# A change to a kernel

A Trainium2 kernel in Tile. Each change is traced through the code before it is run; then its result is given, and at the end why.

## The inputs

From the reference program:

~~~python
D_MODEL = 1024
BATCH = 1
SEQ = 512
DEPTH = 2
S5_WIDTH = D_MODEL // 2
S5_GROUP = 16
S5_GROUPS = S5_WIDTH // S5_GROUP
S5_STATE = 64
DT_MIN = 1e-3
DT_MAX = 1e-1
SB_WIDTH = D_MODEL - S5_WIDTH
SB_HEAD_DIM = 64
SB_HEADS = SB_WIDTH // SB_HEAD_DIM
SB_BLOCK = 128
EVEN_IN = S5_WIDTH + 3 * SB_WIDTH
CONV_WIDTH = D_MODEL
CONV_SIZE = 31
FFN_HIDDEN = 4 * D_MODEL
N_EVEN = (DEPTH + 1) // 2
N_ODD = DEPTH // 2
DEEPNORM_ALPHA = (2 * DEPTH) ** 0.25
DEEPNORM_BETA = (8 * DEPTH) ** -0.25
LN_EPS = 1e-5
kernel_name = "s5_stickbreak_conformer_deepnorm_hybrid"
~~~

The reference program's inputs, by name, type and shape:

~~~text
x: float32 [1, 512, 1024]
ln1_g: float32 [2, 1024]
ln1_b: float32 [2, 1024]
ln2_g: float32 [2, 1024]
ln2_b: float32 [2, 1024]
ffn_w1: float32 [2, 1024, 4096]
ffn_b1: float32 [2, 4096]
ffn_w2: float32 [2, 4096, 1024]
ffn_b2: float32 [2, 1024]
mix_w_in: float32 [1, 1024, 2048]
mix_b_in: float32 [1, 2048]
s5_lambda_re: float32 [1, 32, 64]
s5_lambda_im: float32 [1, 32, 64]
s5_log_dt: float32 [1, 32]
s5_b_re: float32 [1, 32, 64, 16]
s5_b_im: float32 [1, 32, 64, 16]
s5_c_re: float32 [1, 32, 16, 64]
s5_c_im: float32 [1, 32, 16, 64]
s5_d: float32 [1, 512]
s5_w_glu: float32 [1, 512, 1024]
s5_b_glu: float32 [1, 1024]
mix_w_out: float32 [1, 1024, 1024]
mix_b_out: float32 [1, 1024]
conv_w_pw1: float32 [1, 1024, 2048]
conv_b_pw1: float32 [1, 2048]
conv_w_dw: float32 [1, 31, 1024]
conv_b_dw: float32 [1, 1024]
conv_ln_g: float32 [1, 1024]
conv_ln_b: float32 [1, 1024]
conv_w_pw2: float32 [1, 1024, 1024]
conv_b_pw2: float32 [1, 1024]
~~~

## The kernel

This version passes the check below. Parts that the changes do not touch are left out, as marked.

~~~python
import math
from contextlib import ExitStack
import concourse.bass as bass
import concourse.tile as tile
from concourse import mybir
from concourse.masks import make_identity
from concourse._compat import with_exitstack
F32 = mybir.dt.float32
F32R = mybir.dt.float32r
I32 = mybir.dt.int32
AF = mybir.ActivationFunctionType
ALU = mybir.AluOpType
PSUM = bass.MemoryType.PSUM
P = 128
T = 512
H = 256
D = 1024
KT = D // P
ALPHA = 4.0 ** 0.25
EPS = 1e-5
MAGIC = 12582912.0
LOG2E = 1.4426950408889634
LN2HI = 0.693359375
LN2LO = -2.12194440e-4
INV2PI = 0.15915494309189535
C1 = 6.28125
C2 = 0.0019350051879882812
C3 = 3.0199159819e-07
TWOPI = 6.2831850
GELU_C = 0.7978845608028654
GELU_A = 0.044715
CONV = 31
PE_TAPS = ((2, 6, 8, 9, 11, 14, 13, 14), (10, 10, 10, 10, 10, 10, 13, 8))
TAIL = "P60 P70 V60 V70 G61 G71 N0 P71 P61 V61 V71 N1".split()
DBUFS = 6
SPLIT_TILES = 2
FFN_BLOCKS = ((8, 8, 8, 8), (8, 8, 6, 4, 6))
LEAD = 6
TOGETHER = {'fl1': 2}
LN_ON_V = "abcd"
KEEP_FROM = 8
AHEAD = (5, 4)
FJ = 3
BEFORE = (1, 3, 1, 2)
ATT = "sC0 sA0 sB0 sB1 wC0 wB0 sC1 wB1 vB sA1 wA0 wC1 vC wA1 vA"
MIX_BUFS = (3, 4, 1, 4, 3)
WARM = 24
QK_BUFS = (1, 1)
TABLES_FIRST = (0, 1, 2, 3)
ORDER = "q0 s0 y0 s1 y1 a0 rows q1 s2 y2 a1 s3 y3 q2 gelu a2 q3 glu a3".split()
class Weights:
    def __init__(self, tc, ahead):
        self.tc, self.nc, self.ahead = tc, tc.nc, ahead
        self.slots, self.units, self.raw, self.urgent, self.fence, self.hold = [], [], None, True, None, False
        self.done, self.got, self.chunk, self.ready, self.kept = 0, 0, {}, {}, {}
    def add_slots(self, pool, n):
        self.slots += [(pool, len(self.slots) + i) for i in range(n)]
    def fetch(self, i):
        key, src, nk, ncol, off, width = self.units[i]
        if key not in self.chunk:
            self.chunk[key] = self.raw.tile([P, nk, width], F32, tag="raw", name=f"raw{i}", bufs=2)
            self.nc.sync.dma_start(self.chunk[key], src)
    def prep_to(self, n):
        if self.urgent:
            with self.tc.high_priority():
                self._prep(n)
        else:
            self._prep(n)
    def _prep(self, n):
        nc = self.nc
        while self.done < min(n, len(self.units)):
            key, src, nk, ncol, off, width = self.units[self.done]
            if key[0] == "split":
                pool, s = self.slots[self.done % len(self.slots)]
                w = tuple(pool.tile([P, nk, ncol], F32R, tag=f"w{x}{s}", name=f"w{x}{self.done}", bufs=1) for x in ("hi", "lo"))
                for x, d in zip(w, self.kept[key[1]]):
                    nc.gpsimd.dma_start(x, d)
                self.ready[self.done] = w
                self.done += 1
                continue
            self.fetch(self.done)
            raw = self.chunk[key][:, :, off : off + ncol]
            pool, s = self.slots[self.done % len(self.slots)]
            hi = pool.tile([P, nk, ncol], F32R, tag=f"whi{s}", name=f"whi{self.done}", bufs=1)
            lo = pool.tile([P, nk, ncol], F32R, tag=f"wlo{s}", name=f"wlo{self.done}", bufs=1)
            if key[0] == "q":
                i0 = nc.scalar.mul(hi, raw, 0.125).ins
                i1 = nc.vector.scalar_tensor_tensor(lo, raw, 0.125, hi.bitcast(F32), op0=ALU.mult, op1=ALU.subtract).ins
            else:
                i0 = nc.scalar.copy(hi, raw).ins
                i1 = nc.vector.tensor_sub(lo, raw, hi.bitcast(F32)).ins
            if self.fence:
                self.tc.add_manual_dep(i0, self.fence[0], NOSYNC, reason="behind the layer norm")
                self.tc.add_manual_dep(i1, self.fence[1], NOSYNC, reason="behind the layer norm")
            self.ready[self.done] = (hi, lo)
            self.done += 1
    def keep(self, i):
        w = self.next()
        self.kept[i] = tuple(self.tc.dram_tile([P, *w[0].shape[1:]], F32, name=f"kept{x}{i}") for x in "hl")
        for x, d in zip(w, self.kept[i]):
            self.nc.sync.dma_start(d, x.bitcast(F32))
    def first(self):
        self._prep(1)
        self.got += 1
        return self.ready.pop(0)
    def next(self):
        self.prep_to(self.got + 1 + (0 if self.hold else self.ahead))
        r = self.ready.pop(self.got)
        self.got += 1
        return r
def units_of(name, w, k0, nk, cols, width):
    ncol = 1024 // nk
    out = []
    for c in cols:
        base = c // width * width
        src = w[k0 * P : (k0 + nk) * P, base : base + width].rearrange("(k p) n -> p k n", p=P)
        out.append(((name, k0, base), src, nk, ncol, c - base, width))
    return out
SET = {AF.Sin: "trig_and_small", AF.Exp: "natural_log_exp_and_others", AF.Ln: "natural_log_exp_and_others",
       AF.Tanh: "sigmoid_and_others", AF.Sigmoid: "sigmoid_and_others", AF.Silu: "silu_and_others",
       AF.Abs_reciprocal_sqrt: "abs_reciprocal_sqrt_and_small"}
NOSYNC = mybir.DependencyInfo(mybir.DependencyClass.NoSync, mybir.DependencyReason.DATA)
class Act:
    def __init__(self, tc):
        self.tc, self.nc, self.cur, self.load, self.run = tc, tc.nc, None, None, []
    def __call__(self, out, in_, func, **kw):
        want = SET.get(func)
        if want is None:
            return self.nc.scalar.activation(out, in_, func, **kw).ins
        if want != self.cur:
            load = self.nc.scalar.preload_act_table_set(want).ins
            for name in self.run:
                self.tc.add_manual_dep(load, name, NOSYNC, reason="table set")
            self.cur, self.load, self.run = want, load, []
        ins = self.nc.scalar.activation(out, in_, func, **kw).ins
        self.tc.add_manual_dep(ins, self.load.name, NOSYNC, reason="table set")
        self.run.append(ins.name)
@with_exitstack
def kernel_body(ctx: ExitStack, tc: tile.TileContext, a: dict, out: bass.AP):
    nc = tc.nc
    act = Act(tc)
    V, S, G, PE = nc.vector, nc.scalar, nc.gpsimd, nc.tensor
    cst = ctx.enter_context(tc.tile_pool(name="cst", bufs=1))
    pgp = ctx.enter_context(tc.tile_pool(name="pgp", bufs=1))
    def const(shape, name, dt=F32):
        return cst.tile(shape, dt, tag=name, name=name)
    def page(name, dt=F32R):
        return pgp.tile([P, T], dt, tag="pg", name=name, bufs=24)
    X = [const([P, T], f"X{j}") for j in range(KT)]
# ... lines 150 to 170 left out
    PV = const([P, nrow], "PV")
    bq8 = const([P, 4], "bq8")
    PB = const([P, 16], "PB")
    def pv(n, i):
        if n == "mix_b_in":
            return PB[:, i : i + 1]
        return PV[:, vrow[n] + i : vrow[n] + i + 1]
    def split(hi, lo, src):
        i0 = S.copy(hi, src).ins
        i1 = V.tensor_sub(lo, src, hi.bitcast(F32)).ins
        return i0.name, i1.name
    def gemm(ps, w, ksl, xs, c0, c1, start=True, stop=True):
        hi, lo = w
        n = len(xs)
        for k in range(n):
            xh, xl = xs[k]
            for i, (u, v) in enumerate(((hi, xh), (hi, xl), (lo, xh))):
                ins = PE.matmul(ps[:, c0:c1], u[:, k, ksl], v[:, c0:c1], start=start and k == 0 and i == 0,
                                stop=stop and k == n - 1 and i == 2).ins
        return ins
    wpool = ctx.enter_context(tc.tile_pool(name="mw", bufs=1))
    mix = ExitStack()
    mps = mix.enter_context(tc.tile_pool(name="mps", bufs=2, space=PSUM))
    att = mix.enter_context(tc.tile_pool(name="att", bufs=2))
    s5 = mix.enter_context(tc.tile_pool(name="s5", bufs=1))
    w_in, w_glu, w_out = a["mix_w_in"][0], a["s5_w_glu"][0], a["mix_w_out"][0]
    units = units_of("u", w_in, 0, 8, range(0, 512, 128), 128)
    for o in ORDER:
        if o[0] == "q":
            for s in range(1, 4):
                units += units_of("-qkv"[s], w_in, 0, 8, [512 * s + 128 * int(o[1])], 128)
        elif o == "glu":
            for j in range(2):
                units += units_of("glu", w_glu, 0, 4, [256 * j], 256)
                units += units_of("glu", w_glu, 0, 4, [512 + 256 * j], 256)
    units += units_of("mo", w_out, 0, 4, range(0, D, 256), 256)
    def psum(tag, name, bufs):
        return mps.tile([P, T], F32, tag=tag, name=name, bufs=bufs)
    def mm(name):
        return psum("mm", name, MIX_BUFS[0])
    def zz(name):
        return psum("z", name, MIX_BUFS[1])
    def s5ps(name):
        return psum("z", name, MIX_BUFS[1])
    nat = s5.tile([96, P], F32, tag="nat", name="nat")
    V.memset(nat, 0.0)
    brow = s5.tile([16, P], F32, tag="brow", name="brow")
    S.dma_start(nat[0:16, :], a["s5_lambda_re"][0].rearrange("(r g) n -> r (g n)", g=2))
    S.dma_start(nat[16:32, :], a["s5_lambda_im"][0].rearrange("(r g) n -> r (g n)", g=2))
    nsm = s5.tile([96, 34], F32, tag="nsm", name="nsm")
    S.dma_start(nsm[32:48, 0:2], a["s5_log_dt"][0].rearrange("(r g) -> r g", g=2))
    S.dma_start(nsm[64:80, 0:32], a["s5_d"][0].rearrange("(r f) -> r f", f=32))
    S.dma_start(brow, a["mix_b_in"].rearrange("a (r f) -> (a r) f", f=P))
    V.tensor_copy(nat[32:48].rearrange("r (g n) -> r g n", g=2), nsm[32:48, 0:2].unsqueeze(2).broadcast_to([16, 2, 64]))
    V.tensor_copy(nat[64:80].rearrange("r (t f) -> r t f", t=4), nsm[64:80, 0:32].unsqueeze(1).broadcast_to([16, 4, 32]))
    W = Weights(tc, 2)
    W.add_slots(wpool, 3)
    W.raw, W.units = s5, units
    with tc.high_priority():
        W.fetch(0)
    xin = []
    with tc.high_priority():
        for j in range(KT):
            tag, bufs = (("spt", MIX_BUFS[3]), ("wt", MIX_BUFS[4]), ("qh", 1))[(0, 1, 0, 1, 0, 1, 0, 2)[j]]
            xt = att.tile([P, 4, P], F32, tag=tag, name=f"xin{j}", bufs=bufs)
            nc.sync.dma_start(xt, a["x"][0][:, P * j : P * (j + 1)].rearrange("(b p) f -> p b f", p=P))
            xin.append(xt)
    W.fetch(1)
    Braw = s5.tile([P, 2, 16, 16], F32, tag="Braw", name="Braw")
    Craw = [s5.tile([P, 4, P], F32, tag="sp", name=f"Craw{i}", bufs=6) for i in range(2)]
    for i, n in enumerate(("re", "im")):
        nc.sync.dma_start(Braw[:, i], a[f"s5_b_{n}"][0].rearrange("(r g) n q -> (g n) r q", g=2))
        csrc = a[f"s5_c_{n}"][0].rearrange("(i g) p n -> (g p) i n", i=4)
        for h in range(2):
            nc.sync.dma_start(Craw[i][:, :, h * 64 : (h + 1) * 64], csrc)
    warm = psum("av", "warm", MIX_BUFS[2])
    for i in range(WARM):
        ready = PE.transpose(warm[:, :P], ident, ident).ins
    xs, w0, u0 = [], None, mm("u0")
    def u0_part(k, after):
        xh, xl = xs[k]
        for i, (u, v) in enumerate(((w0[0], xh), (w0[0], xl), (w0[1], xh))):
            ins = PE.matmul(u0, u[:, k], v, start=k == 0 and i == 0, stop=k == KT - 1 and i == 2).ins
            tc.add_manual_dep(ins, after, NOSYNC, reason="order of the first products")
            after = ins.name
        return ins
    u0_last = ready
    for j in range(KT):
        ps = (mm if j % 2 else s5ps)(f"xT{j}")
        for b in range(4):
            ins = PE.transpose(ps[:, b * P : (b + 1) * P], xin[j][:, b, :], ident).ins
            if j == 0 or j > 2:
                tc.add_manual_dep(ins, u0_last.name, NOSYNC, reason="order of the first products")
        xh, xl = page(f"x0h{j}"), page(f"x0l{j}")
        with tc.high_priority():
            W.fence = split(xh, xl, ps)
            if j == 0:
                W.fence = None
                w0 = W.first()
        S.copy(X[j], ps)
        xs.append((xh, xl))
        if j > 1:
            u0_last = u0_part(j - 2, ins.name)
        if j == 2:
            parp = zz("parp")
            ins = PE.transpose(parp[:, :96], nat, ident[:96, :96]).ins
            tc.add_manual_dep(ins, u0_last.name, NOSYNC, reason="order of the first products")
            PE.transpose(parp[:, 96:112], brow, ident[:16, :16])
            par = s5.tile([P, 96], F32, tag="par", name="par")
            V.tensor_copy(par, parp[:, :96])
            V.tensor_copy(PB, parp[:, 96:112])
            V.tensor_scalar(bq8, PB[:, 4:8], 0.125, None, op0=ALU.mult)
    for k in (KT - 2, KT - 1):
        u0_last = u0_part(k, u0_last.name)
    W.prep_to(3)
    W.fence = None
    LR, LI, LDT, DD = par[:, 0:16], par[:, 16:32], par[:, 32:48], par[:, 64:80]
    cnt = [0]
    def small(w=16, dt=F32):
        cnt[0] += 1
        return s5.tile([P, w], dt, tag=f"sm{cnt[0]}", name=f"sm{cnt[0]}")
    def ts(o, x, s1, s2, op0, op1):
        V.tensor_scalar(o, x, s1, s2, op0=op0, op1=op1)
        return o
    def tt(o, x, y, op):
        V.tensor_tensor(o, x, y, op=op)
        return o
    def stt(o, x, s, y, op0, op1):
        V.scalar_tensor_tensor(o, x, s, y, op0=op0, op1=op1)
        return o
    def exps(x):
        xc = ts(small(), x, -87.0, 88.0, ALU.max, ALU.min)
        k = ts(small(), xc, LOG2E, MAGIC, ALU.mult, ALU.add)
        ts(k, k, MAGIC, None, ALU.subtract, ALU.bypass)
        r = stt(small(), k, -LN2HI, xc, ALU.mult, ALU.add)
        stt(r, k, -LN2LO, r, ALU.mult, ALU.add)
        s = ts(small(), r, 1.0 / math.factorial(8), None, ALU.mult, ALU.bypass)
        for n in range(7, 0, -1):
            stt(s, s, 1.0 / math.factorial(n), r, ALU.add, ALU.mult)
        ki = ts(small(16, I32), k, 127.0, 8388608.0, ALU.add, ALU.mult)
        p2 = ki.bitcast(F32)
        e = stt(small(), s, 1.0, p2, ALU.add, ALU.mult)
        m = tt(small(), s, p2, ALU.mult)
        em1 = stt(small(), p2, -1.0, m, ALU.add, ALU.add)
        return e, em1
    ts(LR, LR, -1e-4, None, ALU.min, ALU.bypass)
    dt, _ = exps(LDT)
    er, em1 = exps(tt(small(), LR, dt, ALU.mult))
    th = tt(small(), LI, dt, ALU.mult)
    kk = ts(small(), th, INV2PI, MAGIC, ALU.mult, ALU.add)
    ts(kk, kk, MAGIC, None, ALU.subtract, ALU.bypass)
    for c in (C1, C2, C3):
        stt(th, kk, -c, th, ALU.mult, ALU.add)
    sn, cs, ab = small(), small(), small()
    act(sn, th, AF.Sin, scale=0.5)
    act(ab, th, AF.Abs)
    act(cs, ab, AF.Sin, bias=hpi_c, scale=-0.5)
    t1 = tt(small(), er, sn, ALU.mult)
    mi = stt(small(), t1, 2.0, cs, ALU.mult, ALU.mult)
    tt(t1, t1, sn, ALU.mult)
    mr = stt(small(), t1, -2.0, em1, ALU.mult, ALU.add)
    d2, t2 = small(), small()
    tt(d2, LR, LR, ALU.mult)
# ... lines 334 to 342 left out
    tt(t2, mr, LI, ALU.mult)
    tt(ci, ci, t2, ALU.subtract)
    tt(ci, ci, d2, ALU.mult)
    PW = s5.tile([P, 2, 5, 16], F32, tag="PW", name="PW")
    V.memset(PW[:, 0, 0, :], 1.0)
    V.memset(PW[:, 1, 0, :], 0.0)
    ts(PW[:, 0, 1, :], mr, 1.0, None, ALU.add, ALU.bypass)
    V.tensor_copy(PW[:, 1, 1, :], mi)
    def cmul(oR, oI, xR, xI, yR, yI, shape):
        m = [s5.tile(shape, F32, tag=f"cm{len(shape)}{i}", name="cm") for i in range(2)]
        tt(m[0], xR, yR, ALU.mult)
        tt(m[1], xI, yI, ALU.mult)
        oR(m[0], m[1])
        tt(m[0], xR, yI, ALU.mult)
        tt(m[1], xI, yR, ALU.mult)
        oI(m[0], m[1])
    def sub_to(o):
        return lambda x, y: tt(o, x, y, ALU.subtract)
    def add_to(o):
        return lambda x, y: tt(o, x, y, ALU.add)
    for k in (2, 3, 4):
        h = 1 if k < 4 else 2
        cmul(sub_to(PW[:, 0, k, :]), add_to(PW[:, 1, k, :]), PW[:, 0, k - h, :], PW[:, 1, k - h, :],
             PW[:, 0, h, :], PW[:, 1, h, :], [P, 16])
    EE = s5.tile([P, 2, 4, 16], F32, tag="EE", name="EE")
    crb, cib = cr.unsqueeze(1).broadcast_to([P, 4, 16]), ci.unsqueeze(1).broadcast_to([P, 4, 16])
    def rev(o, op):
        def f(x, y):
            for k in range(4):
                tt(o[:, 3 - k, :], x[:, k, :], y[:, k, :], op)
        return f
    cmul(rev(EE[:, 0], ALU.subtract), rev(EE[:, 1], ALU.add), PW[:, 0, 0:4, :], PW[:, 1, 0:4, :], crb, cib, [P, 4, 16])
    r4, u4, uh, ul = small(), small(), small(), small()
    tt(r4, er, er, ALU.mult)
    tt(r4, r4, r4, ALU.mult)
    ts(u4, th, 4.0 * INV2PI, None, ALU.mult, ALU.bypass)
    ts(kk, u4, MAGIC, MAGIC, ALU.add, ALU.subtract)
    tt(u4, u4, kk, ALU.subtract)
    ts(uh, u4, 4096.0, MAGIC, ALU.mult, ALU.add)
    ts(uh, uh, MAGIC, 1.0 / 4096.0, ALU.subtract, ALU.mult)
    tt(ul, u4, uh, ALU.subtract)
    cii = s5.tile([P, P], I32, tag="cii", name="cii")
    G.iota(cii, pattern=[[1, P]], base=0, channel_multiplier=0)
    cix = s5.tile([P, P], F32, tag="cix", name="cix")
    V.tensor_copy(cix, cii)
    def q4(x, q):
        return x[:, 4 * q : 4 * q + 4]
    def spage(name, tag="sp", bufs=6):
        return s5.tile([P, 4, P], F32, tag=tag, name=name, bufs=bufs)
    tabs = []
    def tables(q):
        fa, fb, fr = spage(f"fa{q}"), spage(f"fb{q}"), spage(f"fr{q}")
        for r in range(4):
            k = 4 * q + r
            act(fa[:, r], cix, AF.Copy, scale=uh[:, k : k + 1])
            act(fb[:, r], cix, AF.Copy, scale=ul[:, k : k + 1])
        ts(fr, fa, MAGIC, MAGIC, ALU.add, ALU.subtract)
        V.tensor_tensor(fa, fa, fr, op=ALU.subtract)
        V.tensor_tensor(fa, fa, fb, op=ALU.add)
        ts(fr, fa, MAGIC, MAGIC, ALU.add, ALU.subtract)
        V.tensor_tensor(fa, fa, fr, op=ALU.subtract)
        tc_, ts_ = spage(f"tc{q}", "tabc", 4), spage(f"ts{q}", "tabs", 4)
        act(ts_, fa, AF.Sin, scale=TWOPI)
        act(fb, fa, AF.Abs)
        act(tc_, fb, AF.Sin, bias=hpi_c, scale=-TWOPI)
        tabs.append((tc_, ts_))
    for q in TABLES_FIRST:
        tables(q)
    Gx = s5.tile([P, 2, 4, 4, 2, 16], F32, tag="Gx", name="Gx")
    Cx = s5.tile([P, 2, 4, 5, 2, 16], F32, tag="Cx", name="Cx")
    Tx = s5.tile([P, 4, P], F32, tag="Tx", name="Tx")
    Sx = s5.tile([P, 2, 4, P], F32, tag="Sx", name="Sx")
    for t_ in (Gx, Cx, Tx, Sx):
        G.memset(t_, 0.0)
    U = s5.tile([P, 16, P], F32, tag="U", name="U")
    vv = []
    def halves(o, op, neg=False):
        def f(x, y):
            for h in range(2):
                hp = slice(h * 64, h * 64 + 64)
                dst = o[hp, :, :, h, :]
                if neg:
                    stt(dst, x[hp], -1.0, y[hp], ALU.mult, op)
                else:
                    tt(dst, x[hp], y[hp], op)
        return f
    def s5_states(q):
        bR, bI = (q4(Braw[:, i], q).unsqueeze(2).broadcast_to([P, 4, 4, 16]) for i in range(2))
        eR, eI = (EE[:, i, :, 4 * q : 4 * q + 4].rearrange("p t r -> p r t").unsqueeze(3).broadcast_to([P, 4, 4, 16])
                  for i in range(2))
        cmul(halves(Gx[:, 0], ALU.subtract), halves(Gx[:, 1], ALU.add), eR, eI, bR, bI, [P, 4, 4, 16])
        cR, cI = (q4(Cd[:, i], q).unsqueeze(2).broadcast_to([P, 4, 5, 16]) for i in range(2))
        pR, pI = (PW[:, i, :, 4 * q : 4 * q + 4].rearrange("p t r -> p r t").unsqueeze(3).broadcast_to([P, 4, 5, 16])
                  for i in range(2))
        cmul(halves(Cx[:, 0], ALU.subtract), halves(Cx[:, 1], ALU.subtract, True), pR, pI, cR, cI, [P, 4, 5, 16])
        gt = []
        for i in range(2):
            gp = s5ps(f"gp{q}{i}")
            for r in range(4):
                PE.transpose(gp[:, r * P : (r + 1) * P], Gx[:, i, r].rearrange("p t g q -> p (t g q)"), ident)
            g_ = spage(f"gt{q}{i}", f"gt{i}", 1)
            S.copy(g_, gp.rearrange("p (r c) -> p r c", r=4))
            gt.append(g_)
        tp = s5ps(f"tp{q}")
        for r in range(4):
            for t in range(4):
                for i in range(2):
                    PE.matmul(tp[32 * t : 32 * t + 32, r * P + 32 * t : (r + 1) * P],
                              Gx[:, i, r, 3].rearrange("p g q -> p (g q)"),
                              Cx[:, i, r, 0 : 4 - t].rearrange("p t g q -> p (t g q)"),
                              start=i == 0, stop=i == 1, tile_position=(0, 32 * t))
        tpv = tp.rearrange("p (r c) -> p r c", r=4)
        for t in range(4):
            pp = slice(32 * t, 32 * t + 32)
            S.copy(Tx[pp, :, 32 * t :], tpv[pp, :, 32 * t :])
        co, si = tabs[q]
        vR, vI = s5ps(f"vR{q}"), s5ps(f"vI{q}")
        for r in range(4):
            PE.matmul(vR[:, r * P : (r + 1) * P], gt[0][:, r], U[:, 4 * q + r], start=True, stop=True)
        for r in range(4):
            PE.matmul(vI[:, r * P : (r + 1) * P], gt[1][:, r], U[:, 4 * q + r], start=True, stop=True)
        vRv, vIv = (x.rearrange("p (r c) -> p r c", r=4) for x in (vR, vI))
        m1, m2, m3, m4 = (spage(f"m{k}{q}") for k in range(4))
# ... lines 466 to 469 left out
        tt(m1, m1, m2, ALU.add)
        tt(m3, m3, m4, ALU.subtract)
        dk = spage(f"dk{q}")
        G.affine_select(dk, q4(r4, q).unsqueeze(2).broadcast_to([P, 4, P]), pattern=[[0, 4], [1, P]],
# ... lines 474 to 481 left out
        tt(n2, m2, si, ALU.mult)
        tt(Sx[:, 0, :, 1:], m1[:, :, : P - 1], n1[:, :, : P - 1], ALU.subtract)
        tt(Sx[:, 1, :, 1:], m3[:, :, : P - 1], n2[:, :, : P - 1], ALU.add)
    def s5_outputs(q):
        yp = s5ps(f"yp{q}")
        for r in range(4):
            o = yp[:, r * P : (r + 1) * P]
            PE.matmul(o, Tx[:, r], U[:, 4 * q + r], start=True, stop=False)
            for i in range(2):
                PE.matmul(o, Cx[:, i, r, 1:5].rearrange("p t g q -> p (t g q)"), Sx[:, i, r], start=False, stop=i == 1)
        for r in range(4):
            stt(U[:, 4 * q + r], U[:, 4 * q + r], DD[:, 4 * q + r : 4 * q + r + 1], yp[:, r * P : (r + 1) * P], ALU.mult, ALU.add)
        vv.append(U[:, 4 * q : 4 * q + 4])
    proj_last = []
    Cd = s5.tile([P, 2, 16, 16], F32, tag="Cd", name="Cd")
    def c_states(last):
        with tc.issue_after(last):
            for i in range(2):
                cp = zz(f"cp{i}")
                for b in range(4):
                    PE.transpose(cp[:, b * P : (b + 1) * P], Craw[i][:, b, :], ident)
                cv = cp.rearrange("p (r g q) -> p r g q", g=2, q=16)
                for h in range(2):
                    hp = slice(h * 64, h * 64 + 64)
                    V.tensor_copy(Cd[hp, i], cv[hp, :, h, :])
    def in_proj(tile_i, name):
        w = W.next()
        ps = mm(name)
        proj_last[:] = [gemm(ps, w, slice(0, P), xs, 0, T)]
        return ps, pv("mix_b_in", tile_i)
    Ud = [tc.dram_tile([P, T], F32, name=f"Ud{j}") for j in range(4)]
    for j in range(4):
        ps, b = in_proj(j, f"u{j}") if j else (u0, pv("mix_b_in", 0))
        if j == 1:
            c_states(proj_last[0])
        up = att.tile([P, T], F32, tag="wt", name=f"ue{j}", bufs=MIX_BUFS[4])
        act(up.rearrange("p (t c) -> p c t", t=4), ps.rearrange("p (c t) -> p c t", t=4), AF.Identity, bias=b)
        nc.sync.dma_start(Ud[j], up)
        for t in range(4):
            nc.sync.dma_start(U[32 * t : 32 * t + 32, 4 * j : 4 * j + 4, :],
                              Ud[j].rearrange("(r f) (t c) -> t f r c", r=4, t=4)[t])
    def rows_to_columns():
        rows = s5.tile([P, 2, P], F32, tag="sp", name="rows", bufs=6)
        G.memset(rows, 0.0)
        for n in vecs:
            src = a[n].rearrange("a (r f) -> (a r) f", f=P)
            r0, m = vrow[n], a[n].shape[0] * a[n].shape[1] // P
            done = 0
            while done < m:
                half, at = divmod(r0 + done, P)
                c = min(m - done, P - at)
                nc.sync.dma_start(rows[at : at + c, half, :], src[done : done + c])
                done += c
        pvp = zz("pvp")
        for i in range(2):
            PE.transpose(pvp[:, i * P : (i + 1) * P], rows[:, i, :], ident)
        V.tensor_copy(PV, pvp[:, :nrow])
    def qkv(p):
        r = []
        for s, n in enumerate("qkv"):
            ps, b = in_proj(4 + 4 * s + p, f"{n}{p}")
            if s == 2:
                t_ = att.tile([P, T], F32, tag=n, name=f"{n}{p}")
                act(t_, ps, AF.Identity, bias=b)
            else:
                b = b if s else bq8[:, p : p + 1]
                t_ = tuple(att.tile([P, T], F32R, tag=n + x, name=f"{n}{x}{p}", bufs=QK_BUFS[s]) for x in "hl")
                act(t_[0], ps, AF.Identity, bias=b)
                stt(t_[1], ps, b, t_[0].bitcast(F32), ALU.add, ALU.subtract)
            r.append(t_)
        return r
    cat = [None] * KT
    def attention(p, q_, k_, v_):
        vps = zz(f"vt{p}")
        for b in range(4):
            PE.transpose(vps[:, b * P : (b + 1) * P], v_[:, b * P : (b + 1) * P], ident)
        vt = att.tile([P, 4, P], F32, tag="vt", name=f"vt{p}")
        S.copy(vt, vps.rearrange("p (b c) -> p b c", b=4))
        av = psum("av", f"av{p}", MIX_BUFS[2])
        groups = {}
        for h in range(2):
            groups[f"A{h}"] = ((h, 0, 0),)
            groups[f"B{h}"] = ((h, 1, 0), (h, 3, 384))
            groups[f"C{h}"] = ((h, 2, 0),)
        at = {(h, kb): (g, o) for g, bl in groups.items() for h, kb, o in bl}
        diag = {"A": slice(0, 1), "B": slice(0, 4, 3), "C": slice(0, 1)}
        zs, sps, ws_, summed = {}, {}, {}, [0, 0]
        def mask(x, g):
            x = x.rearrange("p (b c) -> p b c", c=P)[:, diag[g[0]], :]
            return G.affine_select(x, x, pattern=[[0, x.shape[1]], [1, P]], compare_op=ALU.is_gt, fill=0.0,
                                   base=0, channel_multiplier=-1).ins.name
        def scores(g):
            z = zs[g] = zz(f"z{p}{g}")
            for h, kb, o in groups[g]:
                R = slice(64 * h, 64 * h + 64)
                for i, (u, v) in enumerate(((0, 0), (0, 1), (1, 0))):
                    ins = PE.matmul(z[:, o : o + T - P * kb], k_[u][R, P * kb : P * kb + P], q_[v][R, P * kb :],
                                    start=o == 0 and i == 0, stop=i == 2, skip_group_check=True).ins
                    if o or i:
                        tc.add_manual_dep(ins, opened, NOSYNC, reason="the bank's first product")
                    opened = ins.name
            n = H if g[0] == "C" else T
            z = z[:, :n]
            sp = att.tile([P, T], F32, tag="spt", name=f"sp{p}{g}", bufs=MIX_BUFS[3])[:, :n]
            act(sp, z, AF.Abs)
            act(sp, sp, AF.Exp, scale=-1.0)
            act(sp, sp, AF.Ln, bias=1.0)
            stt(sp, z, 0.0, sp, ALU.max, ALU.add)
            mask(sp, g)
            hi = att.tile([P, n], F32R, tag=f"sh{g[0]}", name=f"sh{p}{g}", bufs=1)
            lo = att.tile([P, n], F32R, tag=f"sl{g[0]}", name=f"sl{p}{g}", bufs=1)
            split(hi, lo, sp)
            sps[g] = (hi, lo)
        def weigh(g):
            for h, kb, o in groups[g]:
                for k2 in range(3, kb - 1, -1):
                    g2, o2 = at[h, k2]
                    n = T - P * k2
                    for i in range(2):
                        PE.matmul(zs[g][:, o + P * (k2 - kb) : o + P * (k2 - kb) + n], tri if k2 == kb else negs,
                                  sps[g2][i][:, o2 : o2 + n], start=False, stop=k2 == kb and i == 1, skip_group_check=True)
            n = H if g[0] == "C" else T
            w_ = att.tile([P, T], F32, tag="wt", name=f"w{p}{g}", bufs=MIX_BUFS[4])[:, :n]
            act(w_, zs[g][:, :n], AF.Exp)
            ws_[g] = w_, mask(w_, g)
        def values(c):
            for (_, kb, o), _ in zip(groups[c + "0"], groups[c + "1"]):
                for h in range(2):
                    R = slice(64 * h, 64 * h + 64)
                    summed[h] += 1
                    ins = PE.matmul(av[R, P * kb :], vt[:, kb, R], ws_[f"{c}{h}"][0][:, o : o + T - P * kb],
                                    start=summed[h] == 1, stop=summed[h] == 4, skip_group_check=True).ins
                    tc.add_manual_dep(ins, ws_[f"{c}{1 - h}"][1], NOSYNC, reason="both heads together")
        for x in ATT.split():
            {"s": scores, "w": weigh, "v": values}[x[0]](x[1:])
        ch, cl = page(f"ch{p}"), page(f"cl{p}")
        split(ch, cl, av)
        cat[4 + p] = (ch, cl)
    ys = []
    def gelu():
        Yd = [tc.dram_tile([P, T], F32, name=f"Yd{j}") for j in range(4)]
        for q in range(4):
            g1 = spage(f"g1{q}")
            act(g1, vv[q], AF.Square)
            ts(g1, g1, GELU_A, 1.0, ALU.mult, ALU.add)
            tt(g1, g1, vv[q], ALU.mult)
            act(g1, g1, AF.Tanh, scale=GELU_C)
            stt(g1, g1, 1.0, vv[q], ALU.add, ALU.mult)
            for t in range(4):
                nc.sync.dma_start(Yd[q].rearrange("(r f) (t c) -> t f r c", r=4, t=4)[t], g1[32 * t : 32 * t + 32])
            yf = att.tile([P, T], F32, tag="wt", name=f"yf{q}", bufs=MIX_BUFS[4])
            nc.sync.dma_start(yf, Yd[q])
            yh, yl = page(f"yh{q}"), page(f"yl{q}")
            act(yh, yf, AF.Copy, scale=0.5)
            stt(yl, yf, 0.5, yh.bitcast(F32), ALU.mult, ALU.subtract)
            ys.append((yh, yl))
    def glu():
        for j in range(2):
            wv, wg = W.next(), W.next()
            for i in range(2):
                m, sl = 2 * j + i, slice(i * P, (i + 1) * P)
                pg_, pv_ = mm(f"gg{m}"), mm(f"gv{m}")
                gemm(pg_, wg, sl, ys, 0, T)
                gemm(pv_, wv, sl, ys, 0, T)
                sg = spage(f"sg{m}").rearrange("p r c -> p (r c)")
                act(sg, pg_, AF.Sigmoid, bias=pv("s5_b_glu", 4 + m))
                o = spage(f"go{m}").rearrange("p r c -> p (r c)")
                stt(sg, pv_, pv("s5_b_glu", m), sg, ALU.add, ALU.mult)
                V.tensor_copy(o.rearrange("p (c t) -> p t c", t=4), sg.rearrange("p (t c) -> p t c", t=4))
                ch, cl = page(f"gh{m}"), page(f"gl{m}")
# ... lines 652 to 654 left out
    for o in ORDER:
# ... lines 656 to 667 left out
        elif o == "gelu":
            gelu()
        else:
            glu()
    def accum(nps, xk, name, ncol, first=True, cols=((0, T),), keep=lambda j: ()):
        nj = ncol // P
        ws = []
        for c0, c1 in cols:
            for j in range(KT):
                if len(ws) <= j // nj:
                    ws.append(W.next())
                ps = nps(f"ac{name}{c0}{j}")
                gemm(ps, ws[j // nj], slice((j % nj) * P, (j % nj + 1) * P), xk, c0, c1)
                x = X[j][:, c0:c1]
                if first:
                    stt(x, x, ALPHA, ps[:, c0:c1], ALU.mult, ALU.add)
                else:
                    tt(x, x, ps[:, c0:c1], ALU.add)
                for k in keep(j):
# ... lines 687 to 689 left out
    wp2 = ctx.enter_context(tc.tile_pool(name="w2", bufs=1))
    hid = ctx.enter_context(tc.tile_pool(name="hid", bufs=1))
    nps_ = ctx.enter_context(tc.tile_pool(name="nps", bufs=6, space=PSUM))
    sps_ = ctx.enter_context(tc.tile_pool(name="stp", bufs=2, space=PSUM))
    HALVES = ((0, H), (H, T))
    PAD = CONV - 1
    def nps(name):
        return nps_.tile([P, T], F32, tag="n", name=name)
    def stp(name):
        return sps_.tile([P, T], F32, tag="st", name=name)
    def hpage(name, dt=F32R, w=T):
        return hid.tile([P, PAD + T + 2], dt, tag="hid", name=name, bufs=16)[:, :w]
    def tmp(name, dt=F32):
        return hid.tile([P, T], dt, tag="tmp", name=name, bufs=8)
    def new_x(name):
        return [(page(f"{name}h{j}"), page(f"{name}l{j}")) for j in range(KT)]
# ... lines 706 to 714 left out
    for layer in range(2):
        if layer:
            units += [(("split", i), None, 8, 128, 0, 0) for i in range(24 + LEAD)]
        k0 = 0
        for nb in FFN_BLOCKS[layer]:
            for m in range(k0, k0 + nb, 4):
                units += units_of(f"f1{layer}", a["ffn_w1"][layer], 0, 8, range(max(m, LEAD * layer) * P, min(m + 4, k0 + nb) * P, 128), 256)
                if layer == 0 and m >= KEEP_FROM:
                    keep_at["f", m + 3] = kept[n : n + 2]
                    units += [later[i] for i in kept[n : n + 2]]
                    n += 2
            for j in range(0, KT, 4) if layer == 0 else ():
                units += units_of("f20", a["ffn_w2"][0], k0, nb, range(j * P, (j + 4) * P, 128), 256)
                if k0 + nb < 32:
                    m = 4 if j else 2
                    keep_at["a", k0, j + 3] = kept[n : n + m]
                    units += [later[i] for i in kept[n : n + m]]
                    n += m
            if layer == 0:
                pass
            else:
                for c in (0, 512):
                    for k in range(k0, k0 + nb, 2):
# ... lines 738 to 740 left out
    W.raw, W.urgent, W.ahead = wp2, False, 5
    W.units += units
    class LN:
        def __init__(self, name):
            self.n, self.s = name, {}
        def add(self, j, ys, c0, c1):
            if j == 1:
                self.s[c0] = tmp(f"s{self.n}{c0}")[:, c0:c1]
            if j:
                (V if j == KT - 1 or self.n in LN_ON_V else G).tensor_tensor(self.s[c0], ys[0][:, c0:c1] if j == 1 else self.s[c0], ys[j][:, c0:c1], op=ALU.add)
        def colmean(self, srcs, c0, c1, nm, other):
            last = other() if other else None
            ps = stp(f"{nm}p{self.n}{c0}")[:, c0:c1]
            with tc.issue_after(last) if last else ExitStack():
                for i, src in enumerate(srcs):
                    PE.matmul(ps, ones, src, start=i == 0, stop=i == len(srcs) - 1)
            return ps
        def norm(self, ys, c0, c1, others=(None, None)):
            mu = self.colmean([self.s[c0]], c0, c1, "m", others[0])
            sq = []
            for j, y in enumerate(ys):
                tt(y[:, c0:c1], y[:, c0:c1], mu, ALU.subtract)
                sq.append(tmp(f"sq{self.n}{c0}{j}")[:, c0:c1])
                act(sq[j], y[:, c0:c1], AF.Square)
            for j in range(0, KT, 2):
                tt(sq[j], sq[j], sq[j + 1], ALU.add)
            var = self.colmean(sq[::2], c0, c1, "v", others[1])
            r, t_ = tmp(f"r{self.n}{c0}")[:, c0:c1], tmp(f"t{self.n}{c0}")[:, c0:c1]
            rsqrt(r, t_, var)
            return r
    def rsqrt(r, t_, var):
        act(r, var, AF.Abs_reciprocal_sqrt, bias=eps_c)
        stt(t_, var, EPS, r, ALU.add, ALU.mult)
        tt(t_, t_, r, ALU.mult)
        stt(r, t_, -3.0, r, ALU.add, ALU.mult)
    def ln_to_x(ln, c0, c1, g, b, xs, others):
        r = ln.norm(X, c0, c1, others)
        for j in range(KT):
            y, (xh, xl) = X[j][:, c0:c1], (t_[:, c0:c1] for t_ in xs[j])
            stt(y, y, pv(g[0], g[1] + j), r, ALU.mult, ALU.mult)
            bj = pv(b[0], b[1] + j)
            la = act(xh, y, AF.Identity, bias=bj)
            lv = V.scalar_tensor_tensor(xl, y, bj, xh.bitcast(F32), op0=ALU.add, op1=ALU.subtract).ins
        W.fence = (la.name, lv.name)
    def res_bias(name, b, nxt):
        o = const([P, KT], name)
        stt(o, PV[:, vrow[b[0]] + b[1] : vrow[b[0]] + b[1] + KT], ALPHA,
            PV[:, vrow[nxt[0]] + nxt[1] : vrow[nxt[0]] + nxt[1] + KT], ALU.mult, ALU.add)
        return o
    class Tail:
        def __init__(self, xk, ln, bias):
            self.xk, self.ln, self.bias, self.done = xk, ln, bias, 0
            self.ws = [W.next() for _ in range(len(xk))]
            W.fence = None
        def run(self, n):
            nj = KT // len(self.xk)
            for _ in range(n):
                h, j = divmod(self.done, KT)
                c0, c1 = HALVES[h]
                ps = nps(f"tl{self.ln.n}{c0}{j}")
                last = gemm(ps, self.ws[j // nj], slice((j % nj) * P, (j % nj + 1) * P), self.xk, c0, c1)
                x = X[j][:, c0:c1]
                if self.bias is None:
                    tt(x, ps[:, c0:c1], x, ALU.add)
                else:
                    stt(x, ps[:, c0:c1], self.bias[:, j : j + 1], x, ALU.add, ALU.add)
                self.ln.add(j, X, c0, c1)
                self.done += 1
            return last
    class Lead:
        def __init__(self, n, xs, name):
            self.n, self.xs, self.name, self.held = n, xs, name, []
        def run(self, n):
            for _ in range(n):
                W.hold = True
                self.held.append((W.next(), nps(f"{self.name}{len(self.held)}")))
                W.hold = False
                w, ps = self.held[-1]
                last = gemm(ps, w, slice(0, P), self.xs, *HALVES[0])
            return last
        def finish(self):
            self.run(self.n - len(self.held))
            n, (c0, c1) = TOGETHER.get(self.name, 0), HALVES[1]
            for k, (xh, xl) in enumerate(self.xs):
                for (hi, lo), ps in self.held[:n]:
                    for i, (u, v) in enumerate(((hi, xh), (hi, xl), (lo, xh))):
                        PE.matmul(ps[:, c0:c1], u[:, k, :], v[:, c0:c1], start=k == 0 and i == 0, stop=k == KT - 1 and i == 2)
            for w, ps in self.held[n:]:
                gemm(ps, w, slice(0, P), self.xs, c0, c1)
            W.prep_to(W.got + 2)
            W.fence = None
            return [ps for _, ps in self.held]
    def tail_norm_lead(xk, name, bias, g, b, lead_n, lead_name):
        ln = LN(name)
        t = Tail(xk, ln, bias)
        t.run(KT)
        xs = new_x(f"x{name}")
        lead = Lead(lead_n, xs, lead_name)
        ln_to_x(ln, *HALVES[0], g, b, xs, [lambda n=n: t.run(n) for n in BEFORE[:2]])
        t.run(2 * KT - t.done)
        ln_to_x(ln, *HALVES[1], g, b, xs, [lambda n=n: lead.run(n) for n in BEFORE[2:]])
        return xs, lead.finish()
    def ffn1(layer, bi, k0, nb, xs, fps, first=()):
        hs = []
        for i in range(nb):
# ... lines 846 to 866 left out
    xs, first = tail_norm_lead(cat[4:8], "a", rb[0], ("ln1_g", 0), ("ln1_b", 0), LEAD, "fl0")
    wdw = hid.tile([P, KT, CONV], F32, tag="wdw", name="wdw")
    wdh = hid.tile([P, KT, CONV], F32R, tag="wdh", name="wdh")
    wdl = hid.tile([P, KT, CONV], F32, tag="wdl", name="wdl")
    def taps():
        for f in range(2):
            wn = tmp(f"wn{f}")[:CONV]
            nc.sync.dma_start(wn, a["conv_w_dw"][0][:, f * T : (f + 1) * T])
            ps = stp(f"wd{f}")
            for i in range(4):
                PE.transpose(ps[:, i * 32 : i * 32 + CONV], wn[:, i * P : (i + 1) * P], ident[:CONV, :CONV])
            V.tensor_copy(wdw[:, 4 * f : 4 * f + 4, :], ps[:, :P].rearrange("p (i t) -> p i t", t=32)[:, :, :CONV])
        V.tensor_copy(wdh, wdw)
        V.tensor_sub(wdl, wdw, wdh.bitcast(F32))
# ... lines 881 to 888 left out
    xs, first = tail_norm_lead(hs, "b", rb[1], ("ln2_g", 0), ("ln2_b", 0), 4, "pl")
# ... lines 890 to 905 left out
        hp, hh, hl = hps[j]
# ... lines 907 to 911 left out
    def taps_pe(j, c0=0, c1=T):
        _, hh, hl = hps[j]
        if c0 == 0:
            cps[j] = nps(f"cv{j}")
        n = PE_TAPS[c0 > 0][j]
        for t in range(n):
            dh = hid.tile([P, P], F32R, tag="dh", name=f"dh{j}{t}", bufs=DBUFS)
            dl = hid.tile([P, P], F32R, tag="dl", name=f"dl{j}{t}", bufs=DBUFS)
            act(dh, ident, AF.Copy, scale=wdh.bitcast(F32)[:, j, t : t + 1])
            act(dl, ident, AF.Copy, scale=wdl[:, j, t : t + 1])
            for i, (u, v) in enumerate(((dh, hh), (dh, hl), (dl, hh))):
                PE.matmul(cps[j][:, c0:c1], u, v[:, t + c0 : t + c1], start=t == 0 and i == 0, stop=t == n - 1 and i == 2)
# ... lines 924 to 931 left out
        opened = act(z, hp[:, t + c0 : t + c1], AF.Copy, scale=wdw[:, j, t : t + 1])
# ... lines 933 to 940 left out
    cs_, ws, ps = None, [None] * KT, [None] * KT
# ... lines 942 to 950 left out
        opened = taps_dve(j)
# ... lines 952 to 978 left out
    xs, first = tail_norm_lead(cs_, "d", None, ("ln1_g", 8), ("ln1_b", 8), LEAD, "fl1")
    XT = [None] * KT
    def residual():
        for j in range(KT):
            tt(X[j], xs[j][0].bitcast(F32), xs[j][1].bitcast(F32), ALU.add)
            act(X[j], X[j], AF.Identity, bias=pv("ffn_b2", 8 + j), scale=ALPHA)
        for f in range(2):
            pss = [nps(f"xt{b}{f}") for b in range(4)]
            for b in range(4):
                for i in range(4):
                    PE.transpose(pss[b][:, i * P : (i + 1) * P], X[4 * f + i][:, b * P : (b + 1) * P], ident)
            for b in range(4):
                XT[2 * b + f] = X[4 * f + b]
                S.copy(X[4 * f + b], pss[b])
    def ffn2_tok(ps, hs, b, ws, f):
        nk = len(hs)
        for k in range(nk):
            hh, hl = (t_[:, b * P : (b + 1) * P] for t_ in hs[k])
            wh, wl = (t_[:, k % 2, :] for t_ in ws[k // 2])
            for i, (u, v) in enumerate(((hh, wh), (hl, wh), (hh, wl))):
                PE.matmul(ps, u, v, start=k == 0 and i == 0, stop=k == nk - 1 and i == 2)
# ... lines 1000 to 1024 left out
    for t_ in gb[:2]:
        act(t_, t_, AF.Copy, scale=-0.5)
    ws = [[W.next() for _ in range(nb // 2)] for _ in range(2)]
    moments = {}
    def block(b):
        st = hid.tile([P, 2, 6], F32, tag="bst", name=f"bst{b}", bufs=2)
        mv = hid.tile([P, 4], F32, tag="bmv", name=f"bmv{b}", bufs=2)
        for f in range(2):
            ps = nps(f"h{b}{f}")
            ffn2_tok(ps, hs, b, ws[f], f)
            tt(XT[2 * b + f], XT[2 * b + f], ps, ALU.add)
            V.bn_stats(st[:, f, :], XT[2 * b + f])
        V.bn_aggr(mv[:, 0:2], st)
        rsqrt(mv[:, 2:3], mv[:, 3:4], mv[:, 1:2])
        moments[b] = mv
    def finish(b):
        mv = moments[b]
        ys = [XT[2 * b + f] for f in range(2)]
        for f, y in enumerate(ys):
            stt(y, y, mv[:, 0:1], gb[f], ALU.subtract, ALU.mult)
        for f, y in enumerate(ys):
            stt(y, y, mv[:, 2:3], gb[2 + f], ALU.mult, ALU.add)
            nc.sync.dma_start(out[0][b * P : (b + 1) * P, T * f : T * (f + 1)], y)
# ... lines 1048 to 1052 left out
_INS = ["x", "ln1_g", "ln1_b", "ln2_g", "ln2_b", "ffn_w1", "ffn_b1", "ffn_w2", "ffn_b2", "mix_w_in", "mix_b_in",
# ... lines 1054 to 1056 left out
def kernel(**inputs):
# ... lines 1058 to 1064 left out
    for name in _INS:
        v = _np.ascontiguousarray(inputs[name])
        arrays[f"in_{name}_dram"] = v
        args[name] = nc.dram_tensor(f"in_{name}_dram", v.shape, _mybir.dt.from_np(v.dtype), kind="ExternalInput").ap()
    o = nc.dram_tensor("out_0_dram", (1, 512, 1024), _mybir.dt.float32, kind="ExternalOutput").ap()
# ... lines 1070 to 1074 left out
~~~

## The check

Each version is built for the chip and then run in the instruction-level simulator with its race detector on. The run must end, and the outputs must be finite and agree with the reference within bounds. A version can fail by a data race, a semaphore race, a deadlock, NaN or inf, wrong values, a read of memory that it has not written, or a refusal by the build. The simulator fills memory that was never written with NaN and refuses most reads of bytes that still belong to an earlier tile. Tile gives a tile its slot at its first write; tiles of one tag take their slots in the order in which the code first writes them, while other ready work may be reordered; a deadlock over slots is found when the kernel is built.

## Change 1, to the kernel above

~~~diff
--- before.py
+++ after.py
@@ -42,10 +42,11 @@
 AHEAD = (5, 4)
 FJ = 3
 BEFORE = (1, 3, 1, 2)
-ATT = "sC0 sA0 sB0 sB1 wC0 wB0 sC1 wB1 vB sA1 wA0 wC1 vC wA1 vA"
-MIX_BUFS = (3, 4, 1, 4, 3)
+ATT = "sC sB wC0 wC1 vC wB0 sA wB1 vB wA0 wA1 vA"
+MIX_BUFS = (3, 4, 1, 3, 3)
 WARM = 24
 QK_BUFS = (1, 1)
+SP_BUFS = {"A": 1, "B": 2, "C": 2}
 TABLES_FIRST = (0, 1, 2, 3)
 ORDER = "q0 s0 y0 s1 y1 a0 rows q1 s2 y2 a1 s3 y3 q2 gelu a2 q3 glu a3".split()
 class Weights:
@@ -231,7 +232,7 @@
     xin = []
     with tc.high_priority():
         for j in range(KT):
-            tag, bufs = (("spt", MIX_BUFS[3]), ("wt", MIX_BUFS[4]), ("qh", 1))[(0, 1, 0, 1, 0, 1, 0, 2)[j]]
+            tag, bufs = (("spt", MIX_BUFS[3]), ("wt", MIX_BUFS[4]), ("q", 1))[(0, 1, 0, 1, 0, 1, 0, 2)[j]]
             xt = att.tile([P, 4, P], F32, tag=tag, name=f"xin{j}", bufs=bufs)
             nc.sync.dma_start(xt, a["x"][0][:, P * j : P * (j + 1)].rearrange("(b p) f -> p b f", p=P))
             xin.append(xt)
@@ -540,14 +541,8 @@
         r = []
         for s, n in enumerate("qkv"):
             ps, b = in_proj(4 + 4 * s + p, f"{n}{p}")
-            if s == 2:
-                t_ = att.tile([P, T], F32, tag=n, name=f"{n}{p}")
-                act(t_, ps, AF.Identity, bias=b)
-            else:
-                b = b if s else bq8[:, p : p + 1]
-                t_ = tuple(att.tile([P, T], F32R, tag=n + x, name=f"{n}{x}{p}", bufs=QK_BUFS[s]) for x in "hl")
-                act(t_[0], ps, AF.Identity, bias=b)
-                stt(t_[1], ps, b, t_[0].bitcast(F32), ALU.add, ALU.subtract)
+            t_ = att.tile([P, T], F32, tag=n, name=f"{n}{p}", bufs=2 if s == 2 else QK_BUFS[s])
+            act(t_, ps, AF.Identity, bias=b if s else bq8[:, p : p + 1])
             r.append(t_)
         return r
     cat = [None] * KT
@@ -570,26 +565,31 @@
             x = x.rearrange("p (b c) -> p b c", c=P)[:, diag[g[0]], :]
             return G.affine_select(x, x, pattern=[[0, x.shape[1]], [1, P]], compare_op=ALU.is_gt, fill=0.0,
                                    base=0, channel_multiplier=-1).ins.name
-        def scores(g):
-            z = zs[g] = zz(f"z{p}{g}")
-            for h, kb, o in groups[g]:
-                R = slice(64 * h, 64 * h + 64)
-                for i, (u, v) in enumerate(((0, 0), (0, 1), (1, 0))):
-                    ins = PE.matmul(z[:, o : o + T - P * kb], k_[u][R, P * kb : P * kb + P], q_[v][R, P * kb :],
-                                    start=o == 0 and i == 0, stop=i == 2, skip_group_check=True).ins
-                    if o or i:
-                        tc.add_manual_dep(ins, opened, NOSYNC, reason="the bank's first product")
-                    opened = ins.name
+        def scores(c):
+            for h in range(2):
+                zs[f"{c}{h}"] = zz(f"z{p}{c}{h}")
+            before = None
+            for pair in zip(groups[c + "0"], groups[c + "1"]):
+                for h, kb, o in pair:
+                    R = slice(64 * h, 64 * h + 64)
+                    ins = PE.matmul(zs[f"{c}{h}"][:, o : o + T - P * kb], k_[R, P * kb : P * kb + P], q_[R, P * kb :],
+                                    start=o == 0, stop=True, skip_group_check=True).ins
+                    if before:
+                        tc.add_manual_dep(ins, before, NOSYNC, reason="both heads in turn")
+                    before = ins.name
+            for h in range(2):
+                softened(f"{c}{h}")
+        def softened(g):
             n = H if g[0] == "C" else T
-            z = z[:, :n]
+            z = zs[g][:, :n]
             sp = att.tile([P, T], F32, tag="spt", name=f"sp{p}{g}", bufs=MIX_BUFS[3])[:, :n]
             act(sp, z, AF.Abs)
             act(sp, sp, AF.Exp, scale=-1.0)
             act(sp, sp, AF.Ln, bias=1.0)
             stt(sp, z, 0.0, sp, ALU.max, ALU.add)
             mask(sp, g)
-            hi = att.tile([P, n], F32R, tag=f"sh{g[0]}", name=f"sh{p}{g}", bufs=1)
-            lo = att.tile([P, n], F32R, tag=f"sl{g[0]}", name=f"sl{p}{g}", bufs=1)
+            hi = att.tile([P, n], F32R, tag=f"sh{g[0]}", name=f"sh{p}{g}", bufs=SP_BUFS[g[0]])
+            lo = att.tile([P, n], F32R, tag=f"sl{g[0]}", name=f"sl{p}{g}", bufs=SP_BUFS[g[0]])
             split(hi, lo, sp)
             sps[g] = (hi, lo)
         def weigh(g):
~~~

### Trace

1. The hunks in order.
- Constants: `ATT` becomes 12 entries with paired scores. `MIX_BUFS[3]` (tag `spt`) goes from 4 to 3. `SP_BUFS` is new.
- `xin`: the eighth tile moves from tag `qh` to tag `q`, one slot.
- `qkv`: q and k become single F32 tiles, tags `q` and `k`. The v tile keeps two slots.
- `scores(c)` opens both heads' z banks and interleaves one F32 product per head and block. `softened(g)` holds the old tail. `sh*`/`sl*` take `SP_BUFS` slots: A 1, B 2, C 2.

2. Can the x load stall with three `spt` slots? j=0,2,4,6 use `spt`: four tiles, three slots. j=1,3,5 use `wt`, three slots, and j=7 uses `q`. So xin6's DMA waits for the release of xin0, whose readers are the four transposes of j=0. Those need `ident`, `xin[0]`, the bank of `xT0` and `ready` from the warm-up. Weight unit 0 was fetched before any xin. Nothing there needs xin6 or anything issued behind it: `nat` and `brow` come over the scalar queue. The wait ends, and Tile orders the overwrite behind the PE reads.

3. Does tag `q` fit both uses? xin7 is [P,4,P] F32, 2048 bytes per partition, and q is [P,T] F32, also 2048. Both state one slot, as `QK_BUFS[0]` is 1. q0's write waits for the transposes of j=7, and q0 needs all of `xs` anyway. The order `q0 … a0 … q1` then gives one live q and one live k, which are released by the score products.

4. Are the q, k, v values the same? The weights with key "q" are split with 0.125, and `bias=b if s else bq8[...]` adds the bias times 0.125. For s=1 and 2, b is `pv(...)`. These are the old values without the hi/lo split. The operands in `PE.matmul(..., k_[R, ...], q_[R, ...])` are both plain F32 from SBUF, and one F32 product replaces three partial ones, so precision does not fall. Both operands start at partition 64h, so the row groups agree.

5. Do the z banks hold the right accumulation? For B the pairs are (0,1,0),(1,1,0), then (0,3,384),(1,3,384). Head 0's first product has start true, columns 0:384; head 1's is the same in its own bank. Then columns 384:512 come with start false. The Trainium skill's PSUM page says that a start clears the whole bank's bits, and that a product without it overwrites where the bit is clear. Columns 384:512 were not written since the start, so they overwrite. The chain through `before` keeps the 384 product behind its bank's opener: zB0 first, zB1 first, zB0 second, zB1 second. For A (0:512) and C (0:256) there is one product each, with start.

6. Do the two heads collide in PSUM? They use row tiles 0:64 and 64:128 and may run together. The same page forbids two row tiles in one bank at once. The heads write `zs["B0"]` and `zs["B1"]`, separate tiles and so separate banks. Products that share a bank have the same row group or follow through `weigh`, which waits for the softplus that read the bank.

7. Do the z slots deadlock? Order in tag `z`: vt, C0, C1, B0, B1, A0, A1 over four slots. vt, C0, C1, B0 fill them. B1 takes vt's slot after `S.copy(vt, ...)`, which needs only v. A0 takes C0's after the exponential of wC0, and A1 takes C1's after wC1. wC0 reads sps for k2=3 (B0) and k2=2 (C0), both from `sB` and `sC`, which precede it in the code. No reader needs zA.

8. Does `SP_BUFS["A"] = 1` close a cycle? `sA` makes A0 and A1 before `wA0`, so A1's split waits for shA0 and slA0 to be released. Their only reader is `weigh("A0")` at k2=0, since C stops at k2=2 and B's blocks at 1 and 3. wA0's products read B0 (k2=3,1), C0 (k2=2), A0 and zA0; none reads A1. The table-set chain in `act` covers Abs-free calls such as Exp and Ln, and the split uses `S.copy` outside it. If A1's copy stood ahead on the scalar queue, wB1's exponential would be behind it, but wA0's products do not read wB1. The split then completes, wA1 follows, and vA last.

9. B and C with two slots: B0 and B1 each keep a slot until wA0 and wA1, and likewise C0 and C1. The next p takes them afterwards, in code order.

10. `wt` and `spt`: w goes C0, C1, B0, then B1 on C0's slot, released by vC. A0 and A1 take C1's slot (vC) and B0's slot (vB). vC needs both masks of C, both written before it in the code. The manual dependence in `values` points at the other head's mask, present in `ws_` for each of vC, vB and vA. `spt`: C0, C1, B0, then B1 after C0's split. A1 keeps its slot until wA0, while the rest rotate.

11. Python and shapes: `x[1:]` gives "C" to `scores`, "C0" to `weigh`, "C" to `values`. `softened` stores `sps[g]` for all six groups before the first weigh that reads each: C and B before wC0, A before wA0. `zs[g][:, :n]` is used for reading only, and `weigh` indexes the full tile.

12. Space in `att`: out go ql and kl, 4 KiB, and one `spt`, 2 KiB. In come one more shB and slB, 4 KiB, and shC and slC, 2 KiB at 256 columns. The sum is 0.

13. The order loop is partly left out (656 to 667), as is part of `s5_states`; no verdict is taken from those lines.

14. Weighing: no step ended in a fault. The riskiest new access is the write of shA for A1 into the single slot of A0. It is closed by `for k2 in range(3, kb - 1, -1)` with `at[h, k2]`, which makes wA0 the only weighing that reads A0 and free of A1. The next is the fourth `spt` load, freed by the transposes of j=0. The forecast is that the version builds, runs to its end and agrees with the reference.

Verdict before the run: it passes the check (chance of passing: 87 in 100).

### Result

The version passed the check.

## Why change 1 passed

A near version deadlocked:

~~~text
DeadlockException: Deadlock detected!
Tile w0B1_1133 (needed by I-1134, InstActivation from kernel.py::136) is waiting for a slot of tag 'wt' of pool 'att' (bufs=3); all of that tag's slots are held by w0B0_1091, w0C0_1080, w0C1_1098.
Tile q2_1712 (needed by I-1713, InstActivation from kernel.py::130) is waiting for a slot of tag 'q' of pool 'att' (bufs=1); all of that tag's slots are held by q1_1221.
Tile k2_1745 (needed by I-1746, InstActivation from kernel.py::130) is waiting for a slot of tag 'k' of pool 'att' (bufs=1); all of that tag's slots are held by k1_1254.
[cut]
~~~

From that version to this one:

~~~diff
--- before.py
+++ after.py
@@ -43,5 +43,5 @@
 FJ = 3
 BEFORE = (1, 3, 1, 2)
-ATT = "sC sB wC0 wB0 wC1 sA wB1 vB wA0 vC wA1 vA"
+ATT = "sC sB wC0 wC1 vC wB0 sA wB1 vB wA0 wA1 vA"
 MIX_BUFS = (3, 4, 1, 3, 3)
 WARM = 24
~~~

The tightest place is tag `wt`: three slots, six weight tiles per head pair. A slot comes back only when `values` has read the tile, and `values(c)` needs both heads of c.

In this version `wC0 wC1 vC wB0 sA wB1 vB` fills the slots with C0, C1 and B0. `vC` needs only C0 and C1, so it can run and free a slot for B1. `vB` then frees B0 and B1, and A0 and A1 fit.

The near version's `wC0 wB0 wC1 sA wB1 vB wA0 vC` fills the slots with C0, B0 and C1 before any `values` call. The message shows it: `w0B1_1133` waits for tag `wt`, held by `w0B0_1091`, `w0C0_1080` and `w0C1_1098`. B0 is freed by `vB`, which needs B1. C0 and C1 are freed by `vC`, which the code puts after `vB` on the same `av` columns (256:512 against 128:512 and 384:512), so it likely waits as well. The waits on `q` and `k` for pair 2 are likely consequences.

The deciding rule comes from the code and the message: a slot is freed only after its last reader, and for some held slot of the tag that reader must neither need the tile that waits nor stand behind an instruction that does. The build found the cycle, so nothing reached a chip.

The trace in hindsight. The forecast was right. Step 10 decided it: "B1 on C0's slot, released by vC", with `vC` needing only both C tiles, is exactly what the near version lacks. Recounted, two claims are wrong, though neither changes a conclusion. Step 8 calls `weigh("A0")` the only reader of shA0, but the `V.tensor_sub` of A0's own split reads shA0 too. Step 14 calls A1's write into A0's single shA slot new, but the old code already had `bufs=1` there and `sA1` before `wA0`. Step 12's sum holds: 6 KiB out, 6 KiB in. Step 14 named the single shA slot as riskiest, while the near version shows that `wt` was the tight tag; the shA doubt is closed by `range(3, kb - 1, -1)` with `at[h, k2]` and by the pass. The result also settles the fourth `spt` load and the `q` slot shared with xin7. Step 2 relied on `ident`, whose making is left out.

To carry over. When a schedule string of tiles over few slots is reordered, list the tag's first writes in code order and check that, whenever all slots are full, some reader that frees one needs only tiles already held and is not ordered behind a reader that needs the waiting tile.
